# A change to a kernel

A Trainium2 kernel in raw Bass. Each change is traced through the code before it is run; then its result is given, and at the end why.

## The inputs

From the reference program:

~~~python
D_MODEL = 1024
BATCH = 1
SEQ = 256
DEPTH = 1
CONV_DIM = 512
CONV_WIDTH = 3
NSA_HEADS = 8
NSA_KV_GROUPS = 2
NSA_HPG = NSA_HEADS // NSA_KV_GROUPS
NSA_HEAD_DIM = 64
NSA_DIM = NSA_HEADS * NSA_HEAD_DIM
CMP_LEN = 32
CMP_STRIDE = 16
CMP_HIDDEN = 256
SLC_LEN = 64
SLC_TOPN = 8
SLC_FORCE_BONUS = 1e6
WINDOW = 512
NSA_QBLOCK = 64
GDN_HEADS = 4
GDN_HEAD_DIM = 128
GDN_DIM = GDN_HEADS * GDN_HEAD_DIM
GDN_CONV = 4
GDN_CHUNK = 64
N_BRANCH = 3
BRANCH_DIM = 512
IN_SPLITS = (3 * CONV_DIM, NSA_DIM, 6 * NSA_KV_GROUPS * NSA_HEAD_DIM, 3 * NSA_HEADS, 3 * GDN_DIM, GDN_DIM, GDN_HEADS, GDN_HEADS)
D_IN = 3 * CONV_DIM + NSA_DIM + 6 * NSA_KV_GROUPS * NSA_HEAD_DIM + 3 * NSA_HEADS + 4 * GDN_DIM + 2 * GDN_HEADS
MOE_GROUPS = 4
EXPERTS_PER_GROUP = 8
N_EXPERTS = MOE_GROUPS * EXPERTS_PER_GROUP
TOPK_IN_GROUP = 2
EXPERT_FF = 512
MOE_BLOCK = 256
RMS_EPS = 1e-6
NEG_INF = -1e30
DEPTH_2 = 4
N_MIXERS = 4
N_A = (DEPTH_2 + 3) // 4
N_B = (DEPTH_2 + 2) // 4
N_D = DEPTH_2 // 4
def setup_inputs(seed=0):
    out = dict(first_inputs(seed))
    for name, value in second_inputs(seed + 1).items():
        if name != "x":
            out[name + "_2"] = value
    return out
def setup_inputs(seed=0):
    import zlib
    import numpy as np
    out = dict(_drawn_inputs(seed))
    spreads = {}
    factors = {'nsa_qk_gain': 5.988,
     'cmp_pe': 8.0,
     'gdn_out_gain': 4.898,
     'b_gate': 8.0,
     'b_router_group': 5.395,
     'b_router_expert': 4.738,
     'ada_b_2': 5.105,
     'mlstm_norm_2': 8.0,
     'swa_sinks_2': 8.0,
     'hgrn_lower_bounds_2': 6.007,
     'hgrn_norm_2': 8.0,
     'diff_norm_2': 8.0}
    for name, (base, spread) in spreads.items():
        noise = np.random.default_rng([zlib.crc32(name.encode()), seed]).standard_normal(out[name].shape)
        drawn = base * np.exp(spread * noise) if base else spread * noise
        out[name] = __import__('jax').numpy.asarray(drawn.astype(out[name].dtype))
    for name, factor in factors.items():
        out[name] = (out[name] * factor).astype(out[name].dtype)
    return out
~~~

## The kernel

This version passes the check below. Parts that the changes do not touch are left out, as marked.

~~~python
import itertools
import math
from contextlib import ExitStack
import numpy as np
import concourse.bass as bass
from concourse import mybir
F32 = mybir.dt.float32
F32R = mybir.dt.float32r
I32 = mybir.dt.int32
ALU = mybir.AluOpType
ACT = mybir.ActivationFunctionType
AX = mybir.AxisListType
P = 128
BANK = 512
NEG = -1e30
UNIT = 2048
# ... lines 17 to 25 left out
class Stage:
# ... lines 27 to 41 left out
    def sb(self, name, shape, dt=F32):
        return self.ctx.enter_context(self.nc.sbuf_tensor(f"{self.name}_{name}", shape, dt))
# ... lines 44 to 47 left out
    k.nc, k.T, k.NT, k.stop = nc, T, T // P, None
    sb = lambda name, shape: ctx.enter_context(nc.sbuf_tensor(name, shape, F32))
    k.X = sb("X", [P, k.NT, 1024])
    k.ident = sb("ident", [P, P])
# ... lines 52 to 56 left out
    k.ps = ctx.enter_context(nc.psum_tensor("ps", [P, 8, BANK], F32))
# ... lines 58 to 90 left out
def send(k, sp, weights):
    c, a, z = unit = weights.units[weights.ahead]
    n0, n1 = weights.chunks[c]
    weights.ahead += 1
    slot = k.sent % RING
    k.sent += 1
    with k.nc.allow_non_contiguous_dma("narrow chunk"):
        sp.dma_start(view(weights, unit, k.ring[:, slot, :]),
                     weights.w[a * P:z * P, n0:n1].rearrange("(k p) n -> p k n", p=P)
                     ).then_inc(k.ring_landed[slot], 16)
# ... lines 101 to 112 left out
    after(pool.affine_select(out=half, in_=half, compare_op=ALU.is_ge, fill=0.0, base=0,
                             pattern=[[-2 * b, P // (2 * b)], [0, b]], channel_multiplier=1))
    after(pool.affine_select(out=half, in_=half, compare_op=ALU.is_ge, fill=0.0, base=b - 1,
                             pattern=[[2 * b, P // (2 * b)], [0, b]], channel_multiplier=-1))
# ... lines 117 to 135 left out
class Stream:
    def __init__(self, nc, name, plan, unit, shared, raw_at, half_at):
# ... lines 138 to 148 left out
        self.high, self.split = nc.alloc_semaphore(name + "_high"), nc.alloc_semaphore(name + "_split")
# ... lines 150 to 156 left out
    def place(self, ctx, side=None, first=None):
        for views, name, dt in ((self.raw[:first], "raw", F32), (self.hi, "hi", F32R), (self.lo, "lo", F32R)):
            for i, v in enumerate(views):
                if v is None:
                    at = ctx.enter_context(self.nc.sbuf_tensor(f"{self.name}_{name}{i}", [P, self.unit], dt, side=side))[:]
                    (self.raw if name == "raw" else views)[i] = at
        return self
    def wait_landed(self, eng, n):
        eng.wait_ge(self.landed[n % self.slots], self.due[n])
    def send(self, sp, end):
        while self.sent < min(end, len(self.pieces)):
            n, p = self.sent, self.pieces[self.sent]
            if n >= self.slots:
                before = n - self.slots
                if self.pieces[before].plain:
                    sp.wait_ge(self.used, before + 1)
                else:
                    sp.wait_ge(self.split, self.order[before] + 1)
            with self.nc.allow_non_contiguous_dma("narrow chunk"):
                for cols, src in p.parts:
                    sp.dma_start(p.at(self.raw[n % self.slots])[:, :, cols], src
                                 ).then_inc(self.landed[n % self.slots], 16)
            self.sent += 1
# ... lines 180 to 212 left out
def columns(w, KT, n0, n1, step=4):
# ... lines 214 to 240 left out
        self.k, self.S, self.x, self.chunks, self.marks, self.narrow = k, k.stream, x, [], {}, narrow
# ... lines 242 to 262 left out
        S = self.S
# ... lines 264 to 303 left out
        S = self.S
# ... lines 305 to 313 left out
        S = self.S
# ... lines 315 to 341 left out
    nc, T, ps, S = k.nc, k.T, k.ps, k.stream
# ... lines 343 to 462 left out
def first_hidden(k, name):
    nc, T, NT, ps, S = k.nc, k.T, k.NT, k.ps, k.stream
    with Stage(nc, name) as st:
        full = st.sb("full", [P, 8, T])
        scaled, hh, hs = st.sem("scaled"), st.sem("hh"), st.sem("hs")
# ... lines 468 to 493 left out
        def _(act):
            for i in range(8):
                act.activation(full[:, i, :], ps[:, 4 + i // 2, i % 2 * T:(i % 2 + 1) * T], ACT.Identity,
                               scale=k.cols[:, 0, 2, i:i + 1], bias=k.cols[:, 0, 3, i:i + 1]).then_inc(scaled, 1)
# ... lines 498 to 513 left out
    X = k.X[:].rearrange("p t (c n) -> p (t c) n", c=2)
# ... lines 515 to 517 left out
class PastNorm:
    def __init__(self, k, st, A, layer, room=None):
        self.k, self.A, self.layer = k, A, layer
        self.rows = st.sb("past", [P, 2, 1024]) if room is None else room
        self.landed, self.step, self.done = st.sem("past_landed"), st.sem("past_step"), st.sem("past_done")
# ... lines 523 to 525 left out
    def scale(self, dve, t):
# ... lines 527 to 536 left out
    S = k.stream
# ... lines 538 to 545 left out
    S = k.stream
# ... lines 547 to 557 left out
    S = k.stream
# ... lines 559 to 568 left out
        self.k, self.S, self.y, self.woven, self.turn_banks = k, k.stream, y, woven, turn_banks
# ... lines 570 to 572 left out
        self.turned, self.high, self.split = st.sem("y_turned"), st.sem("y_high"), st.sem("y_split")
# ... lines 574 to 588 left out
        k, S = self.k, self.S
# ... lines 590 to 629 left out
def layer_tail(k, A, layer, y, out):
    nc, T, NT, ps, X, S = k.nc, k.T, k.NT, k.ps, k.X, k.stream
    h_hi, h_lo = k.h_hi, k.h_lo
# ... lines 633 to 639 left out
    with Stage(nc, f"t{layer}") as st:
# ... lines 641 to 645 left out
        turned, xh, xs = st.sem("turned"), st.sem("xh"), st.sem("xs")
        part, gated, step = st.sem("part"), st.sem("gated"), st.sem("step")
        spread, rooted, normed, turned2 = st.sem("spread"), st.sem("rooted"), st.sem("normed"), st.sem("turned2")
        hh, scaled, hs = st.sem("hh"), st.sem("scaled"), st.sem("hs")
# ... lines 650 to 654 left out
        else:
# ... lines 656 to 660 left out
            ada_kept, cols_landed, merged, sums_read = (st.sem(n) for n in ("ada_kept", "cols_landed", "merged", "sums_read"))
# ... lines 662 to 850 left out
        def _(act):
# ... lines 852 to 856 left out
            def modulated(site):
                for i in range(8):
# ... lines 859 to 861 left out
                    act.activation(full[:, i % 4, :], ps[:, turn_bank(i), i % 2 * T:(i % 2 + 1) * T], ACT.Identity,
                                   scale=k.cols[:, 1 - site, 2, i:i + 1], bias=k.cols[:, 1 - site, 3, i:i + 1]
# ... lines 864 to 897 left out
        def _(dve):
# ... lines 899 to 994 left out
            def finish_row(t):
                dve.wait_ge(rooted, NT + t + 1)
# ... lines 997 to 1009 left out
            else:
# ... lines 1011 to 1013 left out
                merge_columns(k, dve, after, 0).then_inc(merged, 1)
# ... lines 1015 to 1031 left out
class AdaptiveRows:
    def __init__(self, k, name, w, thirds, slots, blocks=range(8)):
# ... lines 1034 to 1037 left out
        self.added = nc.alloc_semaphore(name + "_added")
# ... lines 1039 to 1053 left out
    def add(self, dve, count=1):
# ... lines 1055 to 1071 left out
class SiteColumns:
    def __init__(self, k, st, A, layer, site, ada, bank):
        self.k, self.site, self.ada, self.loads = k, site, ada, column_loads(k, A, layer, site)[:-1]
        self.psum, self.wide = k.ps[:, bank, 256:272], k.ps[:, bank, 256:272 + P]
        self.landed, self.summed, self.step = (st.sem(f"site{site}_{n}") for n in ("landed", "summed", "step"))
# ... lines 1077 to 1088 left out
        after = Chain(dve, self.step)
# ... lines 1090 to 1101 left out
NP, SL = NG * NE // 2, 64
def expert_plan(A):
    wg, wu, wd = (A[f"w_expert_{n}"][0] for n in ("gate", "up", "down"))
    pieces = []
    deep = lambda w: w.rearrange("(p k) n -> p k n", p=P)
    for p in range(NP + 1):
        if p < NP:
            pieces += [Piece(deep(w[e])[:, a:a + 4, :], 4, BANK, True)
                       for w in (wg, wu) for a in (0, 4) for e in (2 * p, 2 * p + 1)]
        if p:
            pieces += [Piece(deep(wd[e])[:, f:f + 2, :], 2, 1024, True) for f in (0, 2) for e in (2 * p - 2, 2 * p - 1)]
# ... lines 1113 to 1123 stand in the diff
        part = slice(x % 2 * SL, (x % 2 + 1) * SL)
        for t in range(2):
            last = pe.matmul(out[part, x // 2:x // 2 + 1], perm[:, t, x, :].bitcast(F32),
                             M.gate[:, t, 4 * v + x:4 * v + x + 1], start=t == 0, stop=t == 1, skip_group_check=True)
    return last
def turn_places(k, pe, out, perm):
    for x in (0, 2):
        for t in range(2):
            at = x // 2 * 256 + t * P
            last = pe.transpose(out[:, at:at + P], perm[:, t, x:x + 2, :].rearrange("p x s -> p (x s)").bitcast(F32),
                                k.ident[:])
    return last
def place_unit(dve, M, v):
    shape = [P, 2, 4, SL]
    return dve.tensor_tensor(M.perm[v % 2], M.slots[:].unsqueeze(1).unsqueeze(1).to_broadcast(shape),
                             M.cum[:, :, 4 * v:4 * v + 4].unsqueeze(3).to_broadcast(shape), ALU.is_equal)
def route(k, A, M):
    nc, T, NT, ps, S, X = k.nc, k.T, k.NT, k.ps, k.stream, k.X
    N, R = NG * NE, NG + 1
    with Stage(nc, "rt") as st:
        sb = st.sb
# ... lines 1145 to 1147 left out
        wr, br = k.wr, k.br
        lt, rest, hit, one, two = (sb(n, [P, NT * R, NE]) for n in ("lt", "rest", "hit", "one", "two"))
        asg, both = sb("asg", [P, NT, NG, NE]), sb("both", [P, NT, NG, NE])
# ... lines 1151 to 1157 stand in the diff
        L = R * NE
        logit_at = (96, 316)
        logit = lambda t: ps[:, 7, logit_at[t]:logit_at[t] + L]
        def wide_logit(t, i):
            side = 0 if i < 5 else P - L
            flat, at = wr[:].rearrange("p k n -> p (k n)"), i * L - side
            return ps[:, 7, logit_at[t] - side:logit_at[t] - side + P], flat[:, at:at + P]
        ranks = ps[:, 7, 400:400 + (NT + 1) * N].rearrange("p (t x) -> p t x", t=NT + 1)
        @block.sync
        def _(sp):
            S.send(sp, lent)
            sp.wait_ge(q["squared"], NT)
            S.send(sp, lent + 1)
            sp.wait_ge(q["logits"], 1)
            S.send(sp, lent + 2)
        @block.gpsimd
        def _(pool):
            pool.iota(M.slots[:], pattern=[[1, SL]], base=1, channel_multiplier=0,
                      allow_small_or_imprecise_dtypes=True)
            pool.iota(desc[:], pattern=[[-1, NE]], base=NE, channel_multiplier=0,
                      allow_small_or_imprecise_dtypes=True).then_inc(q["tabled"], 1)
            for t in range(NT):
                pool.wait_ge(q["spread"], t + 1)
                pool.tensor_tensor(ss[:, t:t + 1], ss[:, t:t + 1], k.nhalf[:, 0:1], ALU.pow).then_inc(q["rooted"], 1)
        @block.tensor
        def _(pe):
            for t in range(NT):
                for i in range(8):
                    last = pe.transpose(ps[:, 2 * t + i // 4, i % 4 * P:(i % 4 + 1) * P], X[:, t, i:1024:8], k.ident[:])
                    if i % 4 == 3:
                        last.then_inc(q["turned"], 1)
            stir(k, pe, 5, 2)
            for t in range(NT):
                for i in range(8):
# ... lines 1192 to 1194 left out
                    last = pe.matmul(out, hT[:, i, t * P:(t + 1) * P], at, start=i == 0, stop=i == 7, skip_group_check=True)
            last.then_inc(q["logits"], 1)
# ... lines 1197 to 1199 left out
            pe.wait_ge(q["picked"], 1)
            flat = lambda r: asg[:, r].rearrange("p g e -> p (g e)")
            for t in range(NT):
                for r in range(t + 1):
                    pe.matmul(ranks[:, t, :], k.upto[:] if r == t else k.ones[:], flat(r), start=r == 0, stop=r == t)
            for t in range(NT):
# ... lines 1206 to 1213 stand in the diff
            turn_places(k, pe, ps[:, 4, :], M.perm[0]).then_inc(q["gathered"], 1)
            pe.wait_ge(q["weighted"], 1)
            slot_gates(pe, M, ps[:, 5, :], M.perm[0], 0).then_inc(q["gathered"], 1)
        @block.scalar
        def _(act):
            for t in range(NT):
                act.activation(sq[:, t, :], X[:, t, :], ACT.Square, scale=1.0 / 32, accum_out=ss[:, t:t + 1]
                               ).then_inc(q["squared"], 1)
            for t in range(NT):
                act.wait_ge(q["turned"], 2 * t + 1)
                act.copy(hT[:, 0:4, t * P:(t + 1) * P], ps[:, 2 * t, :].rearrange("p (k s) -> p k s", k=4)
# ... lines 1225 to 1231 stand in the diff
                act.wait_ge(q["gathered"], i // 2 + 1)
                act.activation(M.hg[0][:, i, :], ps[:, i // 2, i % 2 * 256:(i % 2 + 1) * 256], ACT.Copy,
                               scale=k.wgain[:, i:i + 1])
# ... lines 1235 to 1239 left out
        def _(dve):
            after = Chain(dve, q["step"])
            for t in range(NT):
                dve.wait_ge(q["squared"], t + 1)
                dve.tensor_scalar(ss[:, t:t + 1], ss[:, t:t + 1], 1e-6, None, ALU.add).then_inc(q["spread"], 1)
# ... lines 1245 to 1254 stand in the diff
                after(dve.tensor_tensor(hit[:], x, by(best, NE), ALU.is_equal))
                after(dve.tensor_tensor(hit[:], hit[:], order, ALU.mult))
                after(dve.tensor_reduce(b1[:], hit[:], AX.X, ALU.max))
                after(dve.tensor_tensor(mask, hit[:], by(b1[:], NE), ALU.is_equal))
            dve.wait_ge(q["tabled"], 1)
            dve.wait_ge(q["logits"], 1)
            for t in range(NT):
                op = dve.scalar_tensor_tensor(lt[:, R * t:R * (t + 1), :].rearrange("p r e -> p (r e)"), logit(t),
                                              ss[:, t:t + 1], br[:], ALU.mult, ALU.add)
            after(op)
# ... lines 1265 to 1275 left out
            dve.tensor_tensor(asg[:], both[:], wide(pick), ALU.mult).then_inc(q["picked"], 1)
            dve.tensor_tensor(ex[:, :, 0:NG], rows_of(lt)[:, :, 0, 0:NG],
                              tops(m1)[:, :, 0:1].to_broadcast([P, NT, NG]), ALU.subtract)
            dve.tensor_tensor(ex[:, :, NG:2 * NG], tops(m2)[:, :, 1:R], tops(m1)[:, :, 1:R], ALU.subtract
                              ).then_inc(q["chosen"], 1)
            dve.wait_ge(q["picked"], 1)
            dve.wait_ge(q["ranked"], 1)
# ... lines 1283 to 1300 left out
def late_programs(k, A, M, st, kept_sums, flagged, silu_at, prod_at, hid_at):
    nc, NT, ps, S, X = k.nc, k.NT, k.ps, k.stream, k.X
    N, U, FT = NG * NE, 2, 2
# ... lines 1304 to 1312 left out
    turned, copied = st.sem("late_turned"), st.sem("late_copied")
# ... lines 1314 to 1358 left out
    def tensor_pass(pe, found):
# ... lines 1360 to 1369 left out
        def turn(b, u):
# ... lines 1371 to 1373 left out
            last.then_inc(turned, 1)
# ... lines 1375 to 1383 left out
        def close():
            for c in range(2):
                last = pe.matmul(ps[:, 4 + c, :], zero, k.X[:, 0, c * BANK:(c + 1) * BANK],
                                 start=False, stop=True, skip_group_check=True)
            last.then_inc(summed, 1)
        def expert(i, n, m):
# ... lines 1390 to 1395 left out
            if some:
                apply(n - 1, 1)
                if opening:
                    close()
# ... lines 1400 to 1403 left out
                pe.wait_ge(kept, m)
            apply(n, 0, fresh=opening)
        def program():
# ... lines 1407 to 1415 stand in the diff
            for m in range(NT):
                steps(pe, m, expert)
            n = NT * N - 1
            turn(n * U + 1, 1)
            apply(n, 1)
            close()
            pe.wait_ge(kept, NT)
        guarded(pe, found, program)
    def scalar_pass(act, found):
        def copy(b, u):
            act.wait_ge(turned, b + 1)
# ... lines 1427 to 1434 left out
        def program():
            act.wait_ge(rows_turned, 1)
            for i in range(8):
                last = act.activation(xT[:, i, :], ps[:, i // 2, i % 2 * 256:(i % 2 + 1) * 256], ACT.Copy,
                                      scale=k.wgain[:, i:i + 1])
# ... lines 1440 to 1467 left out
def experts(k, A, M):
    nc, NT, ps, S, X = k.nc, k.NT, k.ps, k.stream, k.X
    NF = 4
    y_hi, y_lo = k.last_hi, k.last_lo
    with Stage(nc, "ex") as st:
        silu, prod, hidT = st.sb("silu", [P, BANK]), st.sb("prod", [P, BANK]), st.sb("hidT", [P, NF, P])
        silued, made, turned, copied = (st.sem(n) for n in ("silued", "made", "turned", "copied"))
        raised, kept, spread, added = st.sem("raised"), st.sem("kept"), st.sem("spread"), st.sem("added")
# ... lines 1476 to 1504 left out
        def _(pe):
# ... lines 1506 to 1514 left out
            def turn(p):
# ... lines 1516 to 1518 left out
                last.then_inc(turned, 1)
            def down(p, u):
# ... lines 1521 to 1527 left out
                for f in (2 * u, 2 * u + 1):
                    for c in range(2):
                        for h in range(2):
                            part = slice(h * SL, (h + 1) * SL)
                            last = pe.matmul(ps[part, sum_bank(p) + c, :], hidT[:, f, part],
                                             w[h][:, f - 2 * u, c * BANK:(c + 1) * BANK], start=f == 0, stop=f == NF - 1,
                                             skip_group_check=True)
# ... lines 1535 to 1545 left out
            def draw(v, j):
# ... lines 1547 to 1551 left out
                bank, perm = ps[:, 3, :], M.perm[v % 2]
# ... lines 1553 to 1613 left out
        def _(act):
            def copy(p):
                act.wait_ge(turned, p + 1)
# ... lines 1617 to 1619 left out
            def take(v, j):
# ... lines 1621 to 1625 left out
                else:
                    c = (0, 1, None, 2, 3)[j]
                    for i in (2 * c, 2 * c + 1):
                        last = act.activation(M.hg[v % 2][:, i, :], ps[:, 3, i % 2 * 256:(i % 2 + 1) * 256], ACT.Copy,
                                              scale=k.wgain[:, i:i + 1])
                    last.then_inc(taken, 1)
            def keep(p):
                act.wait_ge(S.used, ends["down", p])
                if p:
                    act.wait_ge(spread, 4 * p)
# ... lines 1636 to 1657 left out
            act.wait_ge(spread, 4 * (NP - 1))
# ... lines 1659 to 1662 left out
        def _(dve):
            def keep(p):
                dve.wait_ge(raised, p + 1)
                for c in range(2):
                    cols = slice(c * BANK, (c + 1) * BANK)
                    dve.tensor_tensor(y_lo[:, cols], ps[:, 4 + c, :], y_hi[:, cols].bitcast(F32),
                                      ALU.subtract).then_inc(kept, 1)
            def add(p, t):
                for c in range(2):
                    cols = slice(c * BANK, (c + 1) * BANK)
                    dve.wait_ge(spread, 4 * p + 2 * t + c + 1)
# ... lines 1674 to 1676 left out
            for p in range(NP):
# ... lines 1678 to 1689 left out
                if p:
                    dve.wait_ge(turned, p)
# ... lines 1692 to 1700 left out
            for c in range(2):
                cols = slice(c * BANK, (c + 1) * BANK)
                dve.wait_ge(last_raised, c + 1)
                dve.tensor_tensor(k.last_lo[:, cols], ps[:, 6 + c, :], k.last_hi[:, cols].bitcast(F32), ALU.subtract
                                  ).then_inc(last_kept, 1)
            late_vector(dve, found)
def moe_block(k, A, site):
    nc, T, NT = k.nc, k.T, k.NT
    N = NG * NE
    with ExitStack() as own:
        sb = lambda name, shape, dt=F32: own.enter_context(nc.sbuf_tensor("moe_" + name, shape, dt))
        M = Kept()
# ... lines 1713 to 1719 stand in the diff
        M.site = site
        k.stream = k.experts.place(own)
        route(k, A, M)
        experts(k, A, M)
# ... lines 1724 to 1741 left out
def first_norm(k, A, gain, masks):
    nc, T, NT, ps, S, X = k.nc, k.T, k.NT, k.ps, k.stream, k.X
    with Stage(nc, "fb") as st:
        h, full = st.sb("h", [P, NT, 1024]), st.sb("full", [P, 4, T])
        ss = st.sb("ss", [P, NT])
        landed = [st.sem(f"landed{t}") for t in range(NT)]
        small, squared, spread, rooted = st.sem("small"), st.sem("squared"), st.sem("spread"), st.sem("rooted")
        normed, turned, scaled, hh, hs = (st.sem(n) for n in ("normed", "turned", "scaled", "hh", "hs"))
# ... lines 1750 to 1760 left out
        def _(act):
            for t in range(NT):
                act.wait_ge(landed[t], 16)
                act.activation(h[:, t, :], X[:, t, :], ACT.Square, scale=1.0 / 32, accum_out=ss[:, t:t + 1]
                               ).then_inc(squared, 1)
# ... lines 1766 to 1768 left out
            for i in range(8):
                act.wait_ge(turned, i // 2 + 1)
                if i % 2 == 0 and i >= 4:
                    act.wait_ge(hs, i // 2 - 1)
                act.activation(full[:, i % 4, :], ps[:, 4 + i // 2, i % 2 * T:(i % 2 + 1) * T], ACT.Copy,
                               scale=gain[:, i:i + 1]).then_inc(scaled, 1)
            S.lift(act, 3)
        @block.gpsimd
        def _(pool):
# ... lines 1778 to 1780 left out
            for t in range(NT):
                pool.wait_ge(spread, t + 1)
                pool.tensor_tensor(ss[:, t:t + 1], ss[:, t:t + 1], k.nhalf[:, 0:1], ALU.pow).then_inc(rooted, 1)
# ... lines 1784 to 1786 left out
        def _(dve):
            for t in range(NT):
                dve.wait_ge(squared, t + 1)
                dve.tensor_scalar(ss[:, t:t + 1], ss[:, t:t + 1], 1e-6, None, ALU.add).then_inc(spread, 1)
            for t in range(NT):
                dve.wait_ge(rooted, t + 1)
                dve.tensor_scalar(h[:, t, :], X[:, t, :], ss[:, t:t + 1], None, ALU.mult).then_inc(normed, 1)
            S.lower(dve, 1)
            for q in range(4):
                at, buf = slice(2 * q, 2 * q + 2), full[:, 2 * q % 4:2 * q % 4 + 2, :]
                dve.wait_ge(scaled, 2 * q + 2)
                dve.tensor_copy(k.h_hi[:, at, :], buf).then_inc(hh, 1)
                dve.wait_ge(hh, q + 1)
                dve.tensor_tensor(k.h_lo[:, at, :], buf, k.h_hi[:, at, :].bitcast(F32), ALU.subtract).then_inc(hs, 1)
            S.lower(dve, 3)
        @block.tensor
        def _(pe):
            for t in range(NT):
                pe.wait_ge(normed, t + 1)
                for i in range(8):
                    at = i % 2 * T + t * P
                    last = pe.transpose(ps[:, 4 + i // 2, at:at + P], h[:, t, i * P:(i + 1) * P], k.ident[:])
                    if t == NT - 1 and i % 2 == 1:
                        last.then_inc(turned, 1)
            open_features(k, pe, lambda kt: (hs, kt // 2 + 1))
def sending(sp, g, plain_mark):
    S = g.S
    for n in range(S.sent, S.reach(g.end, g.end + S.held - 1)):
        before = n - S.slots
# ... lines 1816 to 1821 left out
    def __init__(self, k, st, parts, x, bias, sg, merged, whole=None, U=None):
        self.k, self.bias, self.sg, self.merged, self.whole, self.U = k, bias, sg, merged, whole, U
# ... lines 1824 to 1881 left out
def delta_rule(k, A, masks, B, ada, more):
    nc, T, NT, ps, S = k.nc, k.T, k.NT, k.ps, k.stream
    H, D = 4, 128
    L = masks.shape[1]
    raw, Z, yg = B.raw, B.Z, B.yg
    with Stage(nc, "gd") as st:
        sb = st.sb
# ... lines 1889 to 1897 left out
        Sm, wT = sb("S", [P, H, D]), sb("wT", [P, H, P])
# ... lines 1899 to 1901 left out
        beta, sp_, ab, g, e1, e2, ca, ckd, ckb, ss, fac = (col(n) for n in (
# ... lines 1903 to 1942 left out
            pool.tensor_tensor(f, f, k.nhalf[:, 0:16], ALU.pow).then_inc(q["rooted"], 1)
# ... lines 1944 to 2262 left out
def sparse_attention(k, A, B, yn, ada):
    nc, T, NT, ps, S = k.nc, k.T, k.NT, k.ps, k.stream
    D, H, G = 64, 8, 2
    NC = (T - 32) // 16 + 1
    U = B.U
    with Stage(nc, "ns") as st:
        sb = st.sb
# ... lines 2270 to 2340 left out
            pool.tensor_tensor(nr[:], nr[:], k.nhalf[:, 0:24], ALU.pow).then_inc(q["rooted"], 1)
# ... lines 2342 to 2469 left out
        def chain_act(act):
# ... lines 2471 to 2481 left out
            for n in range(2):
                act.wait_ge(q["q_turned"], n + 1)
                act.activation(qT[:, 2 * n:2 * n + 2, :].rearrange("p k t -> p (k t)"), ps[:, 4 + n, :], ACT.Copy,
                               scale=D ** -0.5).then_inc(q["q_copied"], 1)
# ... lines 2486 to 2524 left out
        def chain_dve(dve):
# ... lines 2526 to 2587 left out
            dve.wait_ge(q["tabled"], 1)
# ... lines 2589 to 2614 left out
            dve.tensor_tensor(pcv[:, :, :NC], pcv[:, :, :NC],
                              flat2(cm).unsqueeze(2).to_broadcast([P, NT * H, NC]), ALU.subtract).then_inc(q["cbiased"], 1)
# ... lines 2617 to 2625 left out
            def bias(i):
# ... lines 2627 to 2629 left out
                if i >= 3:
                    dve.wait_ge(q["turned"], i - 2)
# ... lines 2632 to 2683 left out
def mix_out(k, A, B, yn, whole, ada):
    nc, T, NT, ps, S, X = k.nc, k.T, k.NT, k.ps, k.stream, k.X
    with Stage(nc, "mx") as st:
        yn_hi, yn_lo = (st.sb(n, [P, 4, T], F32R) for n in ("yn_hi", "yn_lo"))
        m_hi, m_lo = (st.sb(n, [P, 8, T], F32R) for n in ("m_hi", "m_lo"))
        turned, high, split = st.sem("turned"), st.sem("high"), st.sem("split")
        m_turned, m_high, m_split = st.sem("m_turned"), st.sem("m_high"), st.sem("m_split")
        x1 = (yn_hi, yn_lo, (split, 2))
        gb = GateAndBranch(k, st, [("br1_0", 1, 1), ("br1_1", 5, 1)], {"br1_0": x1, "br1_1": x1}, {}, B.sg,
                           B.merged, whole=whole)
# ... lines 2694 to 2696 left out
        mine, bias = k.gates[:, 0, :], A["ada_b_2"]
        biased = [nc.alloc_semaphore(f"mx_biased{n}") for n in range(2)]
        row_summed, row_taken = st.sem("row_summed"), st.sem("row_taken")
# ... lines 2700 to 2707 stand in the diff
            pool.wait_ge(ada.added, ada.total)
            pool.dma_start(ada.thirds[2][0:1, :], bias[0, 1:2, 2048:3072], accum_op=ALU.add).then_inc(biased[1], 16)
            pool.wait_ge(biased[1], 16)
        @block.tensor
        def _(pe):
            for h in range(4):
                for t in range(NT):
                    last = pe.transpose(ps[:, 4 + h // 2, h % 2 * T + t * P:h % 2 * T + (t + 1) * P],
                                        yn[:, t, h * P:(h + 1) * P], k.ident[:])
                if h % 2:
                    last.then_inc(turned, 1)
# ... lines 2719 to 2751 left out
        def _(act):
            for n in range(2):
                act.wait_ge(turned, n + 1)
                act.copy(yn_hi[:, 2 * n:2 * n + 2, :].rearrange("p k t -> p (k t)"), ps[:, 4 + n, :]).then_inc(high, 1)
# ... lines 2756 to 2766 left out
        def _(dve):
            for n in range(2):
                at = slice(2 * n, 2 * n + 2)
                dve.wait_ge(high, n + 1)
# ... lines 2771 to 2792 left out
def short_conv(k, B, st):
    T, u, cx = k.T, B.u, B.cx
    ya = u[:, 8:12, :]
    step, padded, gated, high = st.sem("ca_step"), st.sem("padded"), st.sem("ca_gated"), st.sem("ca_high")
    def convolve(dve):
        after = Chain(dve, step)
# ... lines 2799 to 2809 left out
    def lift(act):
        act.wait_ge(gated, 1)
        act.copy(B.ya_hi[:], ya).then_inc(high, 1)
    def lower(dve):
        dve.wait_ge(high, 1)
        dve.tensor_tensor(B.ya_lo[:], ya, B.ya_hi[:].bitcast(F32), ALU.subtract)
    return {("dve", 2): convolve, ("act", 6): lift, ("dve", 7): lower}
def hybrid_block(k, A, masks, third, first_site):
# ... lines 2818 to 2829 stand in the diff
            isb = lambda name, shape: inner.enter_context(nc.sbuf_tensor("fb_" + name, shape, F32))
            B.u, B.raw, B.Z = isb("u", [P, 12, T]), isb("raw", [P, 12, T + 3]), isb("Z", [P, NT, 520])
            B.cwa, B.cw = isb("cwa", [P, 3, 4]), isb("cw", [P, 4, 12])
            B.alog, B.dt, B.gain = isb("alog", [P, 4]), isb("dt", [P, 4]), isb("dgain", [P, 128])
            B.ya_hi, B.ya_lo = (inner.enter_context(nc.sbuf_tensor("fb_" + n, [P, 4, T], F32R))
                                for n in ("ya_hi", "ya_lo"))
            B.cx = isb("cx", [P, 4, T + 2])
            with nc.sbuf_tensor("fb_aw", [P, 4, 1024], F32) as aw:
# ... lines 2838 to 2848 left out
                def features_and_steps(eng, psum, j, n0, n1):
                    if n0 < 1536:
                        return features_to(k, B.raw[:, :, 3:])(eng, psum, j, n0, n1)
                    return copier(nc, eng)(B.sg[:8, 0, 0:T], psum[:8, 0, :])
# ... lines 2853 to 2861 left out
            idle = [B.cx[:].rearrange("p i t -> p (i t)")[:, 0:1024], B.yg[:].rearrange("p t n -> p (t n)")]
            more = AdaptiveRows(k, "ada1", A["ada_w_2"][0, 1], thirds, idle, range(3))
            delta_rule(k, A, masks, B, first, more)
        with (nc.sbuf_tensor("fb_yn", [P, NT, 512], F32) as yn,
              nc.sbuf_tensor("fb_whole", [P, 2, NT, BANK], F32) as B.whole,
              nc.sbuf_tensor("fb_aw2", [P, 3, 1024], F32) as aw):
# ... lines 2868 to 2874 stand in the diff
    nc, T, NT, ps, S = k.nc, k.T, k.NT, k.ps, k.stream
    H, DK, DV = 4, 128, 256
    with ExitStack() as own:
        sb = lambda name, shape: own.enter_context(nc.sbuf_tensor("ml_" + name, shape, F32))
        qkT = sb("qkT", [P, 8, T])
        bg, norm = sb("bg", [P, 8]), sb("norm", [P, 1024])
        with ExitStack() as brief:
            rope = RopeTables(k, brief, A["positions_2"][0], cos, sin)
# ... lines 2883 to 2887 left out
        with Stage(nc, "ml") as st:
# ... lines 2889 to 2895 left out
            sq, ss = rep[:].rearrange("p t u h c -> p t (u h c)"), st.sb("ss", [P, NT, H])
# ... lines 2897 to 2924 left out
            def chain_pe(pe):
# ... lines 2926 to 2948 left out
                for t in range(NT):
# ... lines 2950 to 2956 left out
                    last.then_inc(q["turned"], 1)
# ... lines 2958 to 2968 left out
            def chain_act(act):
# ... lines 2970 to 2980 left out
                for t in range(NT):
                    yield 39 + 4 * t
                    act.wait_ge(q["turned"], t + 1)
                    psum = ps[:, 6, :] if t == 0 else ps[:, 4:6, :].rearrange("p b n -> p (b n)")
                    act.copy(PT[t][:].rearrange("p h s -> p (h s)"), psum).then_inc(q["copied"], 1)
                for t in range(NT):
                    yield 58 + 3 * t
                    act.wait_ge(q["scaled"], t + 1)
                    act.activation(sq[:, t, :], y[:, t, :], ACT.Square).then_inc(q["squared"], 1)
# ... lines 2990 to 3074 left out
                pool.tensor_tensor(sf, sf, k.nhalf[:, :NT * H], ALU.pow).then_inc(q["rooted"], 1)
# ... lines 3076 to 3088 left out
class RopeTables:
    def __init__(self, k, ctx, positions, cos, sin):
        nc, NT, self.half = k.nc, k.NT, 8
        sb = lambda name, shape, dt=F32: ctx.enter_context(nc.sbuf_tensor("rp_" + name, shape, dt))
# ... lines 3093 to 3097 left out
    def steps(self, st, landed, loads):
        step, folded = st.sem("rp_step"), st.sem("rp_folded")
# ... lines 3100 to 3128 left out
class WovenHeads:
# ... lines 3130 to 3132 left out
        self.k, self.S, self.part, self.U, self.preps, self.rotated = k, k.stream, part, U, preps, rotated
        self.units, self.turn_list, self.at, self.turn_at, self.lag = units, turns, at, turn_at, lag
# ... lines 3135 to 3144 left out
        self.step, self.rope_step, self.mix_step = st.sem("step"), st.sem("rope_step"), st.sem("mix_step")
        self.roped, self.turned_in, self.placed = st.sem("roped"), st.sem("turned_in"), st.sem("placed")
        self.scored, self.biased, self.raised = st.sem("scored"), st.sem("biased"), st.sem("raised")
        self.mixed, self.turned, self.turned_out = st.sem("mixed"), st.sem("turned"), st.sem("turned_out")
# ... lines 3149 to 3156 left out
        k, S = self.k, self.S
# ... lines 3158 to 3176 left out
        for n, (c, cols, dst, scale) in enumerate(self.preps):
# ... lines 3178 to 3230 left out
        k, S, N = self.k, self.S, self.end - self.first
# ... lines 3232 to 3240 left out
        for n, (c, cols, dst, scale) in enumerate(self.preps):
# ... lines 3242 to 3265 left out
        k, S, N = self.k, self.S, self.end - self.first
# ... lines 3267 to 3269 left out
    def dve_ropes(self, dve, cos, sin):
        after = Chain(dve, self.rope_step)
        for n, (c, cols, dst, scale) in enumerate(self.preps):
            yield self.mark("rope", n, 10 * (c + 1) + 1)
            heads, copies = self.rotated[n]
            shape = [P, self.k.NT, heads, 8]
# ... lines 3276 to 3291 left out
    def dve_biases(self, dve):
        after = Chain(dve, self.step)
        for i, (t, maps, need) in enumerate(self.units):
# ... lines 3295 to 3302 left out
            for j in range(n):
                low = -3e38 if self.sinks is None else self.sinks[:, maps[0] + 2 * j:maps[0] + 2 * j + 1]
# ... lines 3305 to 3309 left out
        after = Chain(dve, self.mix_step)
# ... lines 3311 to 3335 left out
    nc, T, NT, S = k.nc, k.T, k.NT, k.stream
    H, G, D = 16, 2, 64
    with Stage(nc, "wa") as st:
        sb = st.sb
        U, KD = sb("U", [P, NT, 1280]), sb("KD", [P, NT, G, 2, D])
# ... lines 3341 to 3348 left out
        units, at = [], []
# ... lines 3350 to 3405 left out
def hgrn(k, A, masks, layer, y):
    nc, T, NT, ps, S = k.nc, k.T, k.NT, k.ps, k.stream
# ... lines 3408 to 3410 left out
    with ExitStack() as own:
        sb = lambda name, shape: own.enter_context(nc.sbuf_tensor("hg_" + name, shape, F32))
# ... lines 3413 to 3418 left out
        def decays(st, drained, landed):
            step, astep, centred, raised = st.sem("d_step"), st.sem("d_astep"), st.sem("centred"), st.sem("d_raised")
# ... lines 3421 to 3459 left out
        with Stage(nc, "hg") as st:
            IG, aT, aX = st.sb("IG", [P, NT, 2048]), st.sb("aT", [P, NT, H, P]), st.sb("aX", [P, H, P])
            ss = st.sb("ss", [P, NT, H])
# ... lines 3463 to 3490 left out
                dve.tensor_tensor(e1, c1, mid, ALU.subtract).then_inc(q["spread"], 1)
            def scale(dve, n):
# ... lines 3493 to 3496 left out
                dve.tensor_tensor(e1, e1, halves(Q, v)[1], ALU.mult).then_inc(q["scaled"], 1)
# ... lines 3498 to 3626 left out
                    pool.tensor_tensor(ss[:, t], ss[:, t], k.nhalf[:, :H], ALU.pow).then_inc(q["rooted"], 1)
# ... lines 3628 to 3636 left out
def differential(k, A, cos, sin, layer, y):
    nc, T, NT, S = k.nc, k.T, k.NT, k.stream
# ... lines 3639 to 3641 left out
    with Stage(nc, "df") as st:
        sb = st.sb
        U = sb("U", [P, NT, 3072])
# ... lines 3645 to 3647 left out
        sq, ss = sb("sq", [P, NT, 1024]), sb("ss", [P, 4, NT, 2])
        small, lam_step, dotted, opened = st.sem("small"), st.sem("lam_step"), st.sem("dotted"), st.sem("opened")
        squared, spread, rooted, norm_step = st.sem("squared"), st.sem("spread"), st.sem("rooted"), st.sem("norm_step")
# ... lines 3651 to 3657 left out
        units, turns, at, turn_at = [], [], [], []
# ... lines 3659 to 3681 left out
        early, scaled = EarlyOut(k, st, y, w, 3, (7, 2)), st.sem("y_scaled")
# ... lines 3683 to 3767 left out
    nc, T, NT = k.nc, k.T, k.NT
    with ExitStack() as own:
        sb = lambda name, shape, dt=F32: own.enter_context(nc.sbuf_tensor("sb_" + name, shape, dt))
# ... lines 3771 to 3775 left out
        k.h_hi, k.h_lo = (sb(n, [P, 8, T], F32R) for n in ("h_hi", "h_lo"))
# ... lines 3777 to 3785 left out
def program(nc, A, out):
    T = A["x"].shape[1]
    with ExitStack() as ctx:
# ... lines 3789 to 3791 left out
        k.cols = ctx.enter_context(nc.sbuf_tensor("cols", [P, 2, 4, 8], F32))
        ring = lambda name, n, dt: ctx.enter_context(nc.sbuf_tensor("ring_" + name, [P, n], dt))[:]
        k.shared = ring("raw", 2 * UNIT, F32), ring("hi", UNIT, F32R), ring("lo", UNIT, F32R)
# ... lines 3795 to 3797 left out
        with nc.sbuf_tensor("third", [P, 1024], F32) as third:
# ... lines 3799 to 3813 left out
    shape = tuple(inputs["x"].shape)
# ... lines 3815 to 3818 left out
~~~

## The check

Each version is built for the chip and then run in the instruction-level simulator with its race detector on. The run must end, and the outputs must be finite and agree with the reference within bounds. A version can fail by a data race, a semaphore race, a deadlock, NaN or inf, wrong values, a read of memory that it has not written, or a refusal by the build. The simulator fills memory that was never written with NaN and refuses most reads of bytes that still belong to an earlier tile.

## Change 1, to the kernel above

~~~diff
--- before.py
+++ after.py
@@ -1113,11 +1113,10 @@
     return [("experts", pieces)]
 def gather(pe, M, out, perm, c):
     for i in (2 * c, 2 * c + 1):
-        for w in range(2):
-            for t in range(2):
-                last = pe.matmul(out[:, i % 2 * 256:(i % 2 + 1) * 256], (M.h_hi, M.h_lo)[w][:, t, i:1024:8],
-                                 perm[:, t].rearrange("p x s -> p (x s)"), start=w == t == 0, stop=w == t == 1,
-                                 skip_group_check=True)
+        for t in range(2):
+            last = pe.matmul(out[:, i % 2 * 256:(i % 2 + 1) * 256], M.h[:, t, i:1024:8],
+                             perm[:, t].rearrange("p x s -> p (x s)").bitcast(F32), start=t == 0, stop=t == 1,
+                             skip_group_check=True)
     return last
 def slot_gates(pe, M, out, perm, v):
     for x in range(4):
@@ -1151,7 +1150,7 @@
         m1, m2, b1 = (sb(n, [P, NT * R]) for n in ("m1", "m2", "b1"))
         desc, ss, zg = sb("desc", [P, NE]), sb("ss", [P, NT]), sb("zg", [P, NT])
         ex, w1, w2 = sb("ex", [P, NT, 2 * NG]), sb("w1", [P, NT, NG]), sb("w2", [P, NT, NG])
-        names = ("step squared spread rooted high low turned copied0 copied1 logits tabled picked ranked "
+        names = ("step squared spread rooted scaled turned copied0 copied1 logits tabled picked ranked "
                  "chosen raised weighted placed gathered").split()
         q = {n: st.sem(n) for n in names}
         block = st.block()
@@ -1206,8 +1205,7 @@
                 last = pe.matmul(ranks[:, NT, :], k.ones[:], flat(t), start=t == 0, stop=t == NT - 1)
             last.then_inc(q["ranked"], 1)
             stir(k, pe, 5, 6)
-            pe.wait_ge(q["high"], NT)
-            pe.wait_ge(q["low"], NT)
+            pe.wait_ge(q["scaled"], NT)
             pe.wait_ge(q["placed"], 1)
             for c in range(4):
                 gather(pe, M, ps[:, c, :], M.perm[0], c).then_inc(q["gathered"], 1)
@@ -1225,7 +1223,7 @@
                          ).then_inc(q["copied0"], 1)
             for t in range(NT):
                 act.wait_ge(q["rooted"], t + 1)
-                act.activation(M.h_hi[:, t, :], X[:, t, :], ACT.Copy, scale=ss[:, t:t + 1]).then_inc(q["high"], 1)
+                act.activation(M.h[:, t, :], X[:, t, :], ACT.Copy, scale=ss[:, t:t + 1]).then_inc(q["scaled"], 1)
             act.wait_ge(q["chosen"], 1)
             act.activation(ex[:], ex[:], ACT.Exp).then_inc(q["raised"], 1)
             for i in range(8):
@@ -1245,10 +1243,6 @@
                 dve.wait_ge(q["turned"], 2 * t + 2)
                 dve.tensor_copy(hT[:, 4:8, t * P:(t + 1) * P], ps[:, 2 * t + 1, :].rearrange("p (k s) -> p k s", k=4)
                                 ).then_inc(q["copied1"], 1)
-            for t in range(NT):
-                dve.wait_ge(q["high"], t + 1)
-                dve.scalar_tensor_tensor(M.h_lo[:, t, :], X[:, t, :], ss[:, t:t + 1], M.h_hi[:, t, :].bitcast(F32),
-                                         ALU.mult, ALU.subtract).then_inc(q["low"], 1)
             by = lambda x, n: x.unsqueeze(2).to_broadcast([P, NT * R, n])
             order = desc[:].unsqueeze(1).to_broadcast([P, NT * R, NE])
             def first(x, best, mask):
@@ -1407,9 +1401,8 @@
             for i in range(8):
                 for t in range(NT):
                     at = i % 2 * 256 + t * P
-                    for w, h in enumerate((M.h_hi, M.h_lo)):
-                        last = pe.matmul(ps[:, i // 2, at:at + P], h[:, t, i:1024:8].bitcast(F32), k.ident[:],
-                                         start=w == 0, stop=w == 1, skip_group_check=True)
+                    last = pe.matmul(ps[:, i // 2, at:at + P], M.h[:, t, i:1024:8], k.ident[:], start=True, stop=True,
+                                     skip_group_check=True)
             last.then_inc(rows_turned, 1)
             pe.wait_ge(rows_high, 1)
             pe.wait_ge(cleared, 1)
@@ -1713,7 +1706,7 @@
         M.fac, M.flags, M.over, M.count = sb("fac", [P, NP]), sb("flags", [P, 2], I32), sb("over", [P, 1]), sb("count", [P, N])
         M.cum, M.gate, M.late_gate = (sb(n, [P, NT, N]) for n in ("cum", "gate", "late_gate"))
         M.slots = sb("slots", [P, SL])
-        M.h_hi, M.h_lo = (sb(n, [P, NT, 1024], F32R) for n in ("h_hi", "h_lo"))
+        M.h = sb("h", [P, NT, 1024])
         M.hg = [sb(f"hg{n}", [P, 8, 4 * SL]) for n in range(2)]
         M.perm = [k.shared[2][:, 1024 + b * 512:1536 + b * 512].rearrange("p (t x s) -> p t x s", t=NT, x=4) for b in range(2)]
         M.permT = [k.shared[1][:, 1024 + b * 512:1536 + b * 512].rearrange("p (x t) -> p x t", x=2) for b in range(2)]
@@ -2700,8 +2693,8 @@
         block = st.block()
         @block.sync
         def _(sp):
-            k.experts.send(sp, 3)
             S.send(sp, len(S.pieces))
+            k.experts.send(sp, 8)
         @block.gpsimd
         def _(pool):
             pool.dma_start(mine[0:1, :], bias[0, 0:1, 2048:3072], accum_op=ALU.add).then_inc(biased[0], 16)
@@ -2818,12 +2811,13 @@
     nc, NT, T = k.nc, k.NT, k.T
     B = Kept()
     B.router_landed = first_site.sem("router_landed")
-    with ExitStack() as own:
+    with ExitStack() as own, ExitStack() as brief:
         sb = lambda name, shape, dt=F32: own.enter_context(nc.sbuf_tensor("fb_" + name, shape, dt))
-        k.h_hi, k.h_lo = (sb(n, [P, 8, T], F32R) for n in ("h_hi", "h_lo"))
+        bsb = lambda name, shape, dt=F32: brief.enter_context(nc.sbuf_tensor("fb_" + name, shape, dt, side="right"))
+        k.h_hi, k.h_lo = (bsb(n, [P, 8, T], F32R) for n in ("h_hi", "h_lo"))
         k.stream = Stream(nc, "hs", hybrid_plan(A), 1024, k.shared, (0, 1, 2, 3, None), (0, 1, None, None)).place(own)
-        B.U, B.merged, B.yg = sb("U", [P, NT, 1304]), sb("merged", [P, NT, 1024]), sb("yg", [P, NT, 512])
-        B.sg, B.gbias = sb("sg", [P, NT, BANK]), sb("gbias", [P, 1024])
+        B.U, B.merged, B.yg = bsb("U", [P, NT, 1304]), sb("merged", [P, NT, 1024]), bsb("yg", [P, NT, 512])
+        B.sg, B.gbias = sb("sg", [P, NT, BANK]), bsb("gbias", [P, 1024])
         gain = sb("gain", [P, 8])
         first_norm(k, A, gain, masks)
         with ExitStack() as inner:
@@ -2868,7 +2862,8 @@
             ada = AdaptiveRows(k, "ada2", A["ada_w_2"][0, 1], thirds, [aw[:, b, :] for b in range(3)], range(3, 8))
             sparse_attention(k, A, B, yn, ada)
             B.site.ada = ada
-            k.experts = Stream(nc, "es", expert_plan(A), UNIT, k.shared, (None,) * 13 + (0, 1), ()).place(k.far, "right", 3)
+            brief.close()
+            k.experts = Stream(nc, "es", expert_plan(A), UNIT, k.shared, (None,) * 14 + (0, 1), ()).place(k.far, "right", 8)
             mix_out(k, A, B, yn, B.whole, ada)
     return B.site
 def mlstm(k, A, y, cos, sin):
~~~

### Trace

1. The diff, hunk by hunk.
- `gather`: four F32R matmuls per column become two plain F32 matmuls, on `M.h` and `perm[...].bitcast(F32)`.
- `route` names: `high` and `low` go, `scaled` comes.
- PE in `route`: two waits become `pe.wait_ge(q["scaled"], NT)`.
- ACT in `route`: writes `M.h` and increments `scaled`.
- DVE in `route`: the loop that waits `high` and writes `M.h_lo` is removed.
- Late PE program: one matmul with `M.h` instead of two.
- `moe_block`: two F32R tensors become one F32 tensor `h`.
- `mix_out` SP: `S.send` comes first, then `k.experts.send(sp, 8)` instead of 3.
- `hybrid_block`: `h_hi`, `h_lo`, `U`, `yg`, `gbias` move to `brief` on the right side, closed before the expert stream is placed. That stream gets 14 unshared raw slots, 8 of them in `k.far`.

2. `gather`. For c=0, i=0 the output is columns 0 to 255, with t=0 `start=True` and t=1 `stop=True`. Then i=1 does the same in columns 256 to 511. The groups in the bank follow one another: the second `start` clears written-bits only after the first sum is complete. For c=3, i is 6 and 7, with the same halves. The old `start=w == t == 0` chained to w=0 and t=0, so the new chain keeps one start and one stop per group. `M.h[:, t, i:1024:8]` gives 128 columns over 128 partitions. `perm` has 4*64=256 columns, so 256 fp32 fit half a bank. Both operands are now F32. The same bitcast of `perm` is already an operand in `slot_gates`. No dtype mix remains.

3. Who writes `M.h`? `act.activation(M.h[:, t, :], X[:, t, :], ACT.Copy, scale=ss[:, t:t + 1]).then_inc(q["scaled"], 1)` runs for t=0 and t=1, each after `act.wait_ge(q["rooted"], t + 1)`. All 1024 columns of both rows are written. PE waits `scaled` ≥ 2 before the first `gather`, and only these two increments exist. `M.h` is written in full before it is read. Dropping the residual loses nothing, since `M.h` now holds the full fp32 product.

4. The late program. Each matmul writes its own 128 columns at `i % 2 * 256 + t * P`, with start and stop both true. Nothing accumulates across them, so a `start` that clears bits in a bank does not harm finished data. `rows_turned` is still raised by the last matmul. This closes.

5. The removed DVE block carried waits: `dve.wait_ge(q["high"], t + 1)` for t=0 and t=1. What else did they order? `high` was raised by ACT after `act.wait_ge(q["rooted"], t + 1)`, so DVE passing `high` ≥ 2 knew that GpSimd had finished both `pool.tensor_tensor(ss[:, t:t + 1], ..., ALU.pow).then_inc(q["rooted"], 1)`. Is `ss` read on DVE later? Yes: `dve.scalar_tensor_tensor(lt[...], logit(t), ss[:, t:t + 1], br[:], ALU.mult, ALU.add)`.

6. Do the remaining waits order that read after the pow? The DVE sequence is now: `squared` 1, add to `ss[:, 0:1]` raising `spread`, `turned` 2 with its `copied1` copy; `squared` 2, the same for t=1 with `turned` 4; then `tabled` ≥ 1 and `logits` ≥ 1; then the read of `ss`.
- `tabled` is raised by the second `iota`, issued by GpSimd before the pow loop. It says nothing of the pow.
- `turned` comes from PE transposes of `X`, which need no `ss`.
- `logits` comes from the last PE matmul over `hT`. `hT` is filled by ACT and DVE copies of the transposes. ACT's copies raising `copied0` precede `act.wait_ge(q["rooted"], t + 1)` in its program, so `copied0` cannot carry `rooted`. DVE's `copied1` does not depend on it either.
- The three left-out lines in PE's logit loop are not visible. `q["high"]` no longer exists, and every printed producer of `hT` is free of `rooted`.

7. Could GpSimd's pow be ordered by something indirect? GpSimd waits `spread` t+1, which DVE raises. That orders DVE's add before the pow, the other direction. The pow's only signal is `rooted`, whose only printed waiter is ACT. ACT's later signal `scaled` is waited on only by PE, after `picked`, which DVE raises after the `ss` read. ACT's `raised` follows `chosen`, also after it. No path leads from the pow to the DVE read. On the two engines, the write to `ss[:, t:t+1]` by GpSimd and the DVE read are concurrent. The Trainium skill's architecture page says that engines run independently and meet only through semaphores.

8. Is the read at least likely late in time? The logits take eight matmuls per row after the copies, so the pow often ends first. That is timing, not an order. A stale read would take mean plus epsilon in place of its root inverse, finite but wrong. With the race detector on, the missing edge itself counts.

9. `mix_out` sends. Eight expert pieces are sent with n=0..7, and `n >= self.slots` is false for 16 slots, so no wait. Slots 0 to 7 are placed by `place(k.far, "right", 8)`: `self.raw[:first]` covers them, and each is `None` beforehand. `place(own)` in `moe_block` then fills 8 to 13. All eight targets exist. `S.send` placed first only delays the expert loads, which nothing in this stage is printed as awaiting.

10. Memory. Freed before `mix_out`: 16384 for `h_hi` and `h_lo`, 10432 for `U`, 4096 for `yg`, 4096 for `gbias`, 35008 in all. Added in `k.far`: 5*8192=40960. Net +5952 bytes during `mix_out`; the total cannot be formed, as allocations there are left out. In `moe_block`, one more raw slot (+8192) meets one less row buffer (−8192): net zero.

11. Use after `brief.close()`. `mix_out` in its printed lines uses `B.sg` and `B.merged`, which stay in `own`, its own `m_hi` and `m_lo`, and `yn` and `whole`. None of the five freed tensors appears. `thirds` has left-out lines. The `hs` stream is placed in `own`, so it stays. The second close of `brief` at the end does nothing.

12. Weighing. The arithmetic, coverage of `M.h` and slot indices hold. The space rise in `mix_out` is a minor open risk for the build. The definite fault is the removed `high` wait, which alone carried GpSimd's pow on `ss` to the DVE logit operation. It is missing on every schedule, and the detector should report it in `route`. Forecast: a data race on `ss`.

Verdict before the run: it fails with a data race (chance of passing: 6 in 100).

### Result

The version failed with a data race.

~~~text
RaceCondition: Single-core race (core 0)
READ(rt_ss) without proper synchronization with prior op WRITE(rt_ss) which is Pool instruction #58, but this READ is only synchronized with Pool instructions through #57.
Prior Instruction I-4665 :  PL TensorTensor wait:S[rt_spread]>=1 out=[dt.float32@rt_ss_set:[[2, 128], [1, 1]]] in=[dt.float32@rt_ss_set:[[2, 128], [1, 1]], dt.float32@nhalf_set:[[24, 128], [1, 1]]] op=AluOpType.pow  update:S[rt_rooted]++1
Current Instruction I-4821 : DVE TensorScalarPtr wait:S[rt_logits]>=1 out=[dt.float32@rt_lt_set:[[80, 128], [1, 40]]] in=[dt.float32@ps_set+3680:[[4096, 128], [1, 40]], dt.float32@rt_ss_set:[[2, 128], [1, 1]], dt.float32@br_set:[[40, 128], [1, 40]]] op0=AluOpType.mult reverse0=False op1=AluOpType.add reverse1=False apply_transpose=False is_tensor_scalar_addr=False is_scalar_tensor_tensor=True is_tensor_tensor_scan=False negate_second_output=False 
~~~

## Trying a fix

Steps 5 to 7 found it: Pool #58, I-4665, is the t=0 pow writing rt_ss, and I-4821 is the DVE logit operation, waiting only on rt_logits. The repair gives DVE the pow's own signal, `rooted`, at NT before both reads.

~~~diff
--- before.py
+++ after.py
@@ -1252,4 +1252,5 @@
                 after(dve.tensor_tensor(mask, hit[:], by(b1[:], NE), ALU.is_equal))
             dve.wait_ge(q["tabled"], 1)
+            dve.wait_ge(q["rooted"], NT)
             dve.wait_ge(q["logits"], 1)
             for t in range(NT):
~~~

Both pow instructions raise `rooted`, so NT counts exactly them and orders both `ss` columns before the logit loop. DVE raises both `spread` increments earlier in its program, so no waiting cycle forms. The build and `mix_out` already got past the enlarged buffers. The remaining risk is a hidden fault in the expert slots, whose count went from 15 to 16, or in left-out users of the removed order; that risk is modest. Chance of passing: 87 in 100.

The patched version passed the check.

The run confirms that `dve.wait_ge(q["rooted"], NT)` cures the fault and that no second one was hidden in the simulator; the patched version was not run on a chip. The whole change is kept; only the t=0 logit operation gives up overlap with the t=1 `pow`.

## Why change 1 failed

The rule, from the Trainium skill's architecture page, is that engines meet only through semaphores. Before the change ACT raised `high` only after `act.wait_ge(q["rooted"], t + 1)`, so DVE's wait on `high` carried Pool's completion indirectly. A chip is exposed too: nothing there stops DVE from reading mean square plus epsilon if the `pow` is late. How often that happens was not measured.

The trace in hindsight. The forecast was right, and steps 5 to 7 decided it. Step 6 rested partly on three left-out lines of the logit loop; the message confirms that no order came from them. Steps 10 and 11 left the `mix_out` space and the left-out uses of `thirds` open. The growth recounts as 40960 − 35008 = 5952 bytes, and the patched version, which keeps this layout, passed. That settles these doubts for the build and the simulator.

To carry over. When a removed block takes its semaphore waits with it, list every other engine's work that those waits ordered indirectly. Then check that each later read or write that relied on that order, on that engine or on one that waits for its signals, is still ordered after that work, directly or through a chain of waits.
